# A change to a kernel

A Trainium2 kernel in raw Bass. Each change is traced through the code before it is run; then its result is given, and at the end why.

## The inputs

From the reference program:

~~~python
D_MODEL = 1024
BATCH = 1
SEQ = 256
DEPTH = 1
HEAD_DIM = 64
N_MOBA_HEADS = 6
N_DIFF_HEADS = 6
N_SB_HEADS = 6
DIFF_QK_DIM = HEAD_DIM // 2
MOBA_BLOCK = 256
MOBA_TOPK = 3
MOBA_Q_CHUNK = 64
Q_BLOCK = 128
D_FF = 2816
N_BRANCH = 3
LN_EPS = 1e-5
SUBLN_EPS = 1e-5
MOBA_W = N_MOBA_HEADS * HEAD_DIM
DIFF_QK_W = N_DIFF_HEADS * 2 * DIFF_QK_DIM
DIFF_V_W = N_DIFF_HEADS * HEAD_DIM
SB_W = N_SB_HEADS * HEAD_DIM
IN_SIZES = (MOBA_W, MOBA_W, MOBA_W, DIFF_QK_W, DIFF_QK_W, DIFF_V_W, SB_W, SB_W, SB_W, N_BRANCH * D_MODEL)
N_IN = 3 * MOBA_W + 2 * DIFF_QK_W + DIFF_V_W + 3 * SB_W + N_BRANCH * D_MODEL
F32 = jnp.float32
DEPTH_2 = 2
N_A_LAYERS = DEPTH_2 // 2
N_B_LAYERS = DEPTH_2 - N_A_LAYERS
CONV_WIDTH = 3
N_HEADS = 16
HEAD_DIM_2 = D_MODEL // N_HEADS
N_KV_GROUPS = 4
HEADS_PER_GROUP = N_HEADS // N_KV_GROUPS
CMP_BLOCK = 32
CMP_STRIDE = 16
CMP_HIDDEN = 4 * HEAD_DIM_2
SEL_BLOCK = 64
N_SELECT = 16
WINDOW = 512
N_KV_SLOTS = 6
QUERY_CHUNK = 32
EPS = 1e-6
def setup_inputs(seed=0):
    out = dict(first_inputs(seed))
    for name, value in second_inputs(seed + 1).items():
        if name != "x":
            out[name + "_2"] = value
    return out
def setup_inputs(seed=0):
    import zlib
    import numpy as np
    out = dict(_drawn_inputs(seed))
    spreads = {}
    factors = {'b_gate': 8.0,
     'diff_lambda': 3.325,
     'diff_subln_g': 8.0,
     'ffn_norm_2': 3.505,
     'kv_norm_2': 8.0,
     'cmp_pos_2': 2.876,
     'cmp_b1_2': 41.066,
     'k_norm_2': 8.0,
     'q_norm_2': 8.0}
    for name, (base, spread) in spreads.items():
        noise = np.random.default_rng([zlib.crc32(name.encode()), seed]).standard_normal(out[name].shape)
        drawn = base * np.exp(spread * noise) if base else spread * noise
        out[name] = __import__('jax').numpy.asarray(drawn.astype(out[name].dtype))
    for name, factor in factors.items():
        out[name] = (out[name] * factor).astype(out[name].dtype)
    return out
~~~

## The kernel

This version passes the check below. Parts that the changes do not touch are left out, as marked.

~~~python
from contextlib import ExitStack
import concourse.bass as bass
from concourse import mybir
F32 = mybir.dt.float32
F32R = mybir.dt.float32r
BF16 = mybir.dt.bfloat16
ALU = mybir.AluOpType
ACT = mybir.ActivationFunctionType
AX = mybir.AxisListType
P = 128
D = 1024
KC = D // P
S = 256
NT = S // P
# ... lines 15 to 45 left out
def two_block_kernel(nc, t, out):
# ... lines 47 to 50 left out
    with ExitStack() as ctx:
# ... lines 52 to 83 left out
        X_PLACES = [(0, 0, bank[4]), (1, 0, bank[5]), (0, 1, bank[6]), (1, 1, bank[7])]
        MERGED_FIRST = [(0, 0, bank[6]), (1, 0, bank[7]), (0, 1, bank[0]), (1, 1, bank[1])]
        qk, v_mix, _, oT_hi, oT_lo, gates, b_gate, prob, probT, far, tmp, o_norm = layer_memory([
# ... lines 87 to 129 left out
        _, hT_hi, hT_lo, silu, h = layer_memory([
# ... lines 131 to 133 left out
        conv_v, conv_a, conv_c, conv_y, _, yT_hi, yT_lo, conv_b = layer_memory([
# ... lines 135 to 142 left out
        loaded_x = [[sem(f"loaded_x{i}_{half}") for half in range(2)] for i in range(NT)]
# ... lines 144 to 178 left out
        merged = sem("merged")
# ... lines 180 to 302 left out
        def normed_at(n, tt, which=None):
# ... lines 304 to 308 left out
        MOBA, DIFF, STICK = range(3)
        QKV = {"q, k of moba": ([(0, 256), (256, 256)], 4, 0), "k of moba, q of diff": ([(512, 256), (1152, 256)], 4, 4),
# ... lines 311 to 314 left out
        TILES = [("v of moba, sb",), ("v of diff",), ("q, k of moba",), ("k of moba, q of diff",), ("q, k of diff",),
                 ("gate", MOBA, 0), ("gate", MOBA, 1), ("q, k of sb",), ("branch", MOBA, 0), ("branch", MOBA, 1),
                 ("k, v of sb",), ("gate", DIFF, 0), ("gate", DIFF, 1), ("branch", DIFF, 0), ("branch", DIFF, 1),
                 ("gate", STICK, 0), ("gate", STICK, 1), ("branch", STICK, 0), ("branch", STICK, 1)]
        MIX_SLABS = [(i, kh) for i, what in enumerate(TILES[:16]) for kh in range(1 if what[0] == "branch" else 2)]
# ... lines 320 to 324 left out
        DIFF_GATED = 14
        MOBA_GATED = MIX_SLABS.index((TILES.index(("gate", MOBA, 1)), 1))
# ... lines 327 to 331 left out
        def summed_at(u):
            return (u - 3) // 2 if u % 2 == 1 and (u - 3) // 2 // BC == DIFF else None
# ... lines 334 to 337 left out
        def pair_of(tile):
            if tile == len(TILES) - 1:
# ... lines 340 to 343 left out
        def ends(d):
            tile, kh = MIX_SLABS[d]
            return tile if kh == 1 or TILES[tile][0] == "branch" else None
        def branch_slab(b, half):
            return MIX_SLABS.index((TILES.index(("branch", b, half)), 0))
        def before(u):
            return u if u // HEADS == DIFF or u == 2 * HEADS else u - 1
# ... lines 351 to 358 left out
        SCORES = [[3, 4, 5], [0, 1, 2]]
# ... lines 360 to 378 left out
        def width_of(k):
            n = max(m for m in range(len(phases)) if first_slab[m] <= k)
            d = k - first_slab[n]
            narrow = phases[n] == MIXER and d < len(MIX_SLABS) and TILES[MIX_SLABS[d][0]][0] in ("v of diff", "branch")
# ... lines 383 to 385 left out
        def _(sp):
# ... lines 387 to 430 left out
            for n, kind in enumerate(phases):
                s0 = first_slab[n]
                if kind == FFN:
                    gate, up, down = ffn_weights(ffn_number[n])
                    def gate_up(j, kh):
                        def pieces(slot):
                            dst = raw[:, slot, :].rearrange("p (k n) -> p k n", k=4)
                            at = slice(256 * j, 256 * (j + 1))
                            return [(dst[:, :, 0:256], half_rows(gate, kh)[:, :, at]),
# ... lines 440 to 460 left out
                elif kind == MIXER:
                    w = t["w_in"][0]
                    for d, (tile, kh) in enumerate(MIX_SLABS):
                        what = TILES[tile]
# ... lines 465 to 468 left out
                        if what[0] == "gate":
                            c0 = GATE0 + what[1] * D + what[2] * 512
                            load(s0 + d, columns(w, kh, [(c0, 256), (c0 + 256, 256)]))
                        elif what[0] == "branch":
                            wb = t[("w_br_moba", "w_br_diff", "w_br_sb")[what[1]]][0]
                            src = wb[:, what[2] * 512:(what[2] + 1) * 512].rearrange("(k p) n -> p k n", p=P)
# ... lines 475 to 478 left out
                        else:
                            spans = QKV[what[0]][0]
                            load(s0 + d, columns(w, kh, spans, sum(c for _, c in spans)))
                    for d in range(KC // 2):
                        load(s0 + 32 + d, rows(t["w_out"][0], 2 * d))
                elif kind == CONV:
# ... lines 485 to 494 left out
                elif kind == KV:
# ... lines 496 to 509 left out
                elif kind == NSA:
# ... lines 511 to 527 left out
        def _(pool):
# ... lines 529 to 595 left out
        def _(act):
# ... lines 597 to 599 left out
                slot, width = k % SLOTS, width_of(k)
                act.wait_ge(arrived[slot], 32 * (k // SLOTS + 1))
                nc.scalar.activation(w_hi[:, slot, 0:width], raw[:, slot, 0:width], ACT.Copy).then_inc(high_ready, 1)
            highs = [0]
            def split_to(k):
                while highs[0] <= k:
                    split(highs[0])
                    highs[0] += 1
            def evacuate_input(index, order=TOKENS_FIRST, first=0):
                for place, (tt, q, src) in enumerate(order, first):
                    act.wait_ge(xT_psum, 4 * index + place + 1)
                    nc.scalar.activation(xT_hi[:, 4 * q:4 * q + 4, tt * P:(tt + 1) * P],
                                         src[:].rearrange("p (k m) -> p k m", k=4), ACT.Copy).then_inc(xT_high, 1)
            def norm(n, tiles=range(NT)):
                if has_rms(n):
                    for tt in tiles:
                        for half in range(2):
                            if phases[n] == KV:
                                act.wait_ge(summed, summed_before(n))
                            elif half == 0:
                                act.wait_ge(row_half, rows_before[n] + tt + 1)
                            elif has_ln(n):
                                act.wait_ge(normed, normed_at(n, tt, LN))
                            else:
                                act.wait_ge(summed, summed_before(n) + tt + 1)
                            at, total = slice(half * 512, (half + 1) * 512), (8, 14)[half] + tt
                            nc.scalar.activation(z_sb[:, tt, at], x_sb[:, tt, at], ACT.Square,
                                                 accum_out=stats[:, total:total + 1]).then_inc(squared, 1)
            def boundary(n):
                split_to(first_slab[n + 1] + 5 - tail(n))
                if n < last:
                    for tt in range(NT):
                        norm(n, [tt])
                        if tt == 1:
                            split_to(first_slab[n + 1] + 3)
                        evacuate_input(inputs_before(n + 1), TOKENS_FIRST[2 * tt:2 * tt + 2], 2 * tt)
                        if tt == 0 and has_ln(n):
                            split_to(first_slab[n + 1] + 3)
            def opening_part(kh, c, chunks, done):
                at = slice(512 * c, 512 * (c + chunks))
                nc.scalar.activation(w_hi[:, kh, at], raw[:, kh, at], ACT.Copy).then_inc(done, 1)
            nc.scalar.preload_act_table_set("silu_and_others")
            evacuate_input(0, X_PLACES[0:1])
            act.wait_ge(first_arrived, 32)
            opening_part(0, 0, 2, first_high)
            act.wait_ge(arrived[0], 32)
            opening_part(0, 2, 1, first_high)
            opening_part(0, 3, 1, high_ready)
            evacuate_input(0, X_PLACES[1:4], 1)
            act.wait_ge(second_arrived, 32)
            opening_part(1, 0, 2, second_high)
            act.wait_ge(arrived[1], 32)
            opening_part(1, 2, 2, high_ready)
            highs[0] = 2
            split_to(LEAD - 1)
            for n, kind in enumerate(phases):
                s0 = first_slab[n]
                if kind == MIXER:
                    def tile_out(tile):
                        what = TILES[tile]
                        if what[0] in QKV:
                            _, blocks, first = QKV[what[0]]
                            act.wait_ge(slab_used, s0 + MIX_SLABS.index((tile, 1)) + 1)
                            if what[0] == "k, v of sb":
                                nc.scalar.activation(v_mix[:, :, 2 * BW:2 * BW + 256], pair_of(tile)[1][:].rearrange("p (t n) -> p t n", t=NT),
                                                     ACT.Copy).then_inc(pair_read[tile % 2], 1)
                            for i in range(blocks // 2):
                                at, src = first + 2 * i, pair_of(tile)[i][:].rearrange("p (k m) -> p k m", k=2)
                                queries = min(2, max(0, 4 * BC + BC - at)) if at >= 4 * BC else 0
                                if 0 < queries < 2:
                                    nc.scalar.activation(qk[:, at:at + queries, :], src[:, 0:queries, :], ACT.Copy, scale=HD ** -0.5)
                                    at, src, queries = at + queries, src[:, queries:, :], 0
                                nc.scalar.activation(qk[:, at:first + 2 * i + 2, :], src, ACT.Copy,
                                                     scale=HD ** -0.5 if queries else 1.0).then_inc(pair_read[tile % 2], 1)
                    def sigmoids(tile):
                        what = TILES[tile]
                        if what[0] == "gate" and what[2] == 1:
# ... lines 677 to 683 stand in the diff
                            act.wait_ge(gate_sum, 4 * b + 2 * half + tt + 1)
                            nc.scalar.activation(g, g, ACT.Sigmoid).then_inc(gated, 1)
                    def logs_of(u):
                        p, z, k = prob[:, u % 2, :], bank[4 + u % 2][:, 0:BW], 3 * (u - 2 * HEADS)
                        act.wait_ge(scored, u + 1)
                        act.wait_ge(probT_psum, before(u))
                        nc.scalar.activation(p, z, ACT.Abs).then_inc(logs, 1)
                        act.wait_ge(logs, k + 1)
                        nc.scalar.activation(p, p, ACT.Exp, scale=-1.0).then_inc(logs, 1)
                        act.wait_ge(logs, k + 2)
                        nc.scalar.activation(p, p, ACT.Ln, bias=1.0).then_inc(logs, 1)
                    def weights_of(u):
                        b = u // HEADS
                        if b == STICK:
                            p = prob[:, u % 2, :]
                            act.wait_ge(score_read, u + 1)
                            nc.scalar.activation(p, p, ACT.Exp).then_inc(prob_ready, 1)
                            return
                        scale = HD ** -0.5 if b == MOBA else DIFF_SCALE
                        act.wait_ge(neg_ready, u + 1)
                        for m in range(1 if b == MOBA else 2):
                            side = u % 2 if b == MOBA else m
                            for i, at in enumerate((ROWS_A, ROWS_B)):
                                c = 2 * m + i
                                ins = nc.scalar.activation(prob[:, side, at], prob[:, side, at], ACT.Exp, scale=scale,
                                                           bias=head_max[:, u % 2, c:c + 1],
                                                           accum_out=head_sum[:, u % 2, c:c + 1])
                        ins.then_inc(exped, 1)
                    def transposed(u):
                        act.wait_ge(probT_psum, u + 1)
                        if u >= 2:
                            act.wait_ge(o_psum, u - 1)
                        nc.scalar.activation(probT[:, u % 2, :], bank[6][:, 0:BW], ACT.Copy).then_inc(probT_ready, 1)
                    def pair_out(p, src):
                        b = p // BC
                        if b > 0:
                            act.wait_ge(slab_used, s0 + branch_slab(b - 1, 1) + 1)
                        nc.scalar.activation(oT_hi[:, p % BC, :], src, ACT.Copy).then_inc(oT_high, 1)
                    def pair_begins(p):
                        act.wait_ge(o_psum, 2 * p + 2)
                        if p // BC != DIFF:
                            pair_out(p, bank[7][:, 0:S])
                            return
                        k = p - BC
                        act.wait_ge(oT_ready, p - 1)
                        nc.scalar.activation(o_of[p % 2], bank[7][:, 0:S], ACT.Copy).then_inc(o_copied, 1)
                        act.wait_ge(o_copied, k + 1)
                        nc.scalar.activation(ms_of[p % 2], o_of[p % 2], ACT.Square).then_inc(o_square, 1)
                    def pair_roots(p):
                        k = p - BC
                        act.wait_ge(o_spread, k + 1)
                        if k > 0:
                            act.wait_ge(o_normed, k)
                        nc.scalar.activation(o_root, ms_of[p % 2], ACT.Ln).then_inc(o_log, 1)
                        act.wait_ge(o_log, k + 1)
                        nc.scalar.activation(o_root, o_root, ACT.Exp, scale=-0.5).then_inc(o_rstd, 1)
                    def tiles(i, leave):
                        for d in ROUND[i]:
                            if ends(d) is not None:
                                leave(ends(d))
                    split_to(s0 + 2 + MIX_LEAD)
                    tile_out(TILES.index(("q, k of moba",)))
                    split_to(s0 + 4 + MIX_LEAD)
                    nc.scalar.preload_act_table_set("natural_log_exp_and_others")
                    weights_of(0)
                    split_to(s0 + 5 + MIX_LEAD)
                    tile_out(TILES.index(("k of moba, q of diff",)))
                    split_to(s0 + 7 + MIX_LEAD)
                    for u in range(3 * HEADS):
                        ended, behind = ended_at(u), normed_pair(u)
                        early = behind is not None and u >= 2 * HEADS
                        if early:
                            act.wait_ge(o_normed, behind - BC + 1)
                            pair_out(behind, o_of[behind % 2])
                        tiles(u + 1, tile_out)
                        transposed(u)
                        if u + 1 == 2 * HEADS:
                            logs_of(u + 1)
                            logs_of(u + 2)
                        if ended is not None and ended // BC == DIFF:
                            pair_begins(ended)
                        if u + 1 < 3 * HEADS:
# ... lines 766 to 771 stand in the diff
                            act.wait_ge(o_normed, LAST_NORM - BC + 1)
                            pair_out(LAST_NORM, o_of[LAST_NORM % 2])
                        if u > 0 and MOBA_GATED in ROUND[u]:
                            split_to(s0 + ROUND[u][-1] + MIX_LEAD)
# ... lines 776 to 784 stand in the diff
                            pair_roots(summed_at(u))
                        tiles(u + 1, sigmoids)
                        if u != 3 * HEADS - 2 and MOBA_GATED not in ROUND[u + 1]:
                            split_to(s0 + ROUND[u + 1][-1] + MIX_LEAD)
                    pair_begins(3 * BC - 1)
                    gate_half(STICK, 0)
                    split_to(s0 + 34)
                    evacuate_input(inputs_before(n) + 1, MERGED_FIRST[0:2])
                    gate_half(STICK, 1)
                    split_to(s0 + 35)
                    evacuate_input(inputs_before(n) + 1, MERGED_FIRST[2:4], 2)
                    boundary(n)
                if kind == CONV:
                    split_to(s0 + 4)
                    for half in range(2):
                        act.wait_ge(slab_used, s0 + 2 * half + 2)
                        for tt in range(NT):
                            nc.scalar.activation(conv_b[:, tt, 512 * half:512 * (half + 1)], bank[2 * half + tt][:], ACT.Copy)\
                                .then_inc(conv_b_ready, 1)
                        split_to(s0 + 5 + 2 * half)
                    for j in range(4):
                        k = s0 + 4 + 2 * j
                        split_to(k + LEAD)
                        act.wait_ge(slab_used, k + 2)
                        if j >= 2:
                            act.wait_ge(conv_v_ready, j - 1)
                        nc.scalar.activation(conv_c[:, j % 2, :], bank[4 * (j % 2)][:], ACT.Copy).then_inc(conv_c_ready, 1)
                        split_to(k + 1 + LEAD)
                        act.wait_ge(conv_y_ready, j + 1)
                        nc.scalar.activation(yT_hi[:, 2 * j:2 * j + 2, :], conv_y[:, j % 2, :].rearrange("p (k m) -> p k m", k=2),
                                             ACT.Copy).then_inc(yT_high, 1)
                    boundary(n)
                if kind == KV:
                    split_to(s0 + 4)
                    act.wait_ge(xc_zero, 1)
                    nc.scalar.activation(tokens_of(xc_hi)[:, :, GROUPS, 0:32:2], cols[:, POS:POS + 32].rearrange("p (a c) -> p a c", a=2),
                                         ACT.Copy).then_inc(xc_high, 1)
                    split_to(s0 + 5)
                    for tt in range(NT):
                        norm(n, [tt])
                    def keys_out(slot, used):
                        v = (v_sel, v_win)[slot]
                        act.wait_ge(slab_used, s0 + used)
                        for tt in range(NT):
                            nc.scalar.activation(key_sq[:, slot, tt, :], bank[2 * slot + tt][:, 0:S], ACT.Square).then_inc(key_squared, 1)
                        for tt in range(NT):
                            nc.scalar.activation(v[:, tt, :], bank[2 * slot + tt][:, S:2 * S], ACT.Copy).then_inc(values_ready, 1)
                    keys_out(0, 2)
                    split_to(s0 + 8)
                    act.wait_ge(slab_used, s0 + 5)
                    for kv in range(2):
                        for gp in range(2):
                            src = bank[4 + kv][HD * gp:HD * (gp + 1), :].rearrange("p (b m) -> p b m", b=2)
                            for on in range(2):
                                nc.scalar.activation(tokens_of(xc_hi)[HD * on:HD * (on + 1), kv, gp:GROUPS:2, 0:S - on], src[:, :, on:S],
                                                     ACT.Copy).then_inc(xc_high, 1)
                    split_to(s0 + 9)
                    keys_out(1, 6)
                    evacuate_input(inputs_before(n + 1), TOKENS_FIRST[0:2])
                    split_to(s0 + 10)
                    def hidden_out(kv):
                        act.wait_ge(slab_used, s0 + 8 + 2 * kv)
                        nc.scalar.activation(hid_row[:, kv, :], bank[6 + kv][0:CMP_ROWS, 0:CMP_HID], ACT.Copy).then_inc(hid_rows, 1)
                    def hidden_gelu(kv):
                        act.wait_ge(bias_ready, kv + 1)
                        for hb in range(2):
                            nc.scalar.activation(hid[:, kv, hb, :], hidden_of(kv, hb)[:, 0:GROUPS * 16], ACT.Gelu_apprx_tanh,
                                                 bias=cmp_bias[:, kv, hb:hb + 1]).then_inc(hid_ready, 1)
                    hidden_out(0)
                    evacuate_input(inputs_before(n + 1), TOKENS_FIRST[2:4], 2)
                    split_to(s0 + 11)
                    hidden_gelu(0)
                    hidden_out(1)
                    split_to(s0 + 12)
                    hidden_gelu(1)
                    split_to(s0 + 13)
                    act.wait_ge(cmp_psum, 1)
                    nc.scalar.activation(kc_sq[:], bank[6][0:GROUPS * 16, 0:HD], ACT.Square, accum_out=kc_ms[:, 0:1]).then_inc(kc_squared, 1)
# ... lines 863 to 966 left out
        def _(dve):
# ... lines 968 to 991 left out
            def add_output(n, tt, factor, y_at):
# ... lines 993 to 995 left out
                for half in range(2):
                    if tt == 1 and n == last and half == 0:
                        dve.wait_ge(last_half, 1)
                    elif tt == 1:
# ... lines 1000 to 1087 left out
            for n, kind in enumerate(phases):
                s0 = first_slab[n]
                if kind == MIXER:
                    def tile_out(tile):
                        what, src = TILES[tile], pair_of(tile)
                        if what[0] in QKV and QKV[what[0]][1] == 0:
                            dve.wait_ge(slab_used, s0 + MIX_SLABS.index((tile, 1)) + 1)
                            for tt in range(NT):
                                if what[0] == "v of moba, sb":
                                    nc.vector.tensor_copy(v_mix[:, tt, 2 * BW + 256:3 * BW], src[tt][:, BW:512])
                                c0 = 0 if what[0] == "v of moba, sb" else BW
                                nc.vector.tensor_copy(v_mix[:, tt, c0:c0 + BW], src[tt][:, 0:BW]).then_inc(pair_read[tile % 2], 1)
                        elif what[0] == "gate":
                            _, b, half = what
# ... lines 1102 to 1104 left out
                            if b > 0:
                                dve.wait_ge(merged, 4 * b)
# ... lines 1107 to 1110 left out
                        elif what[0] == "branch":
                            _, b, half = what
                            at = slice(half * 512, (half + 1) * 512)
                            dve.wait_ge(slab_used, s0 + branch_slab(b, half) + 1)
                            for tt in range(NT):
                                dve.wait_ge(gated, 4 * b + 2 * half + tt + 1)
                                y = z_sb[:, tt, at]
                                if b == MOBA:
                                    nc.vector.tensor_tensor(y, gates[:, tt, at], src[tt][:], ALU.mult).then_inc(merged, 1)
                                else:
                                    dve.wait_ge(merged, 4 * b)
                                    step(nc.vector.tensor_tensor(gates[:, tt, at], gates[:, tt, at], src[tt][:], ALU.mult))
                                    nc.vector.tensor_tensor(y, y, gates[:, tt, at], ALU.add).then_inc(merged, 1)
                            dve.wait_ge(merged, 4 * b + 2 * half + 2)
# ... lines 1125 to 1146 left out
                    def weights_of(u):
# ... lines 1148 to 1163 left out
                        if b == DIFF:
# ... lines 1165 to 1168 left out
                        if b == DIFF:
# ... lines 1170 to 1190 left out
                    diff_branch = TILES.index(("branch", DIFF, 0))
                    def tiles(i):
# ... lines 1193 to 1205 left out
                    for u in range(3 * HEADS):
# ... lines 1207 to 1211 left out
                        tiles(u + 1)
# ... lines 1213 to 1227 left out
                        if u == DIFF_GATED:
                            split_to(s0 + low_of(u, True))
                            tile_out(diff_branch)
                        if ended is not None and ended // BC != DIFF:
# ... lines 1232 to 1241 left out
                    tile_out(TILES.index(("branch", STICK, 0)))
                    split_to(s0 + 34)
                    tile_out(TILES.index(("gate", STICK, 1)))
                    evacuate_input(inputs_before(n) + 1, MERGED_FIRST[0:2])
                    tile_out(TILES.index(("branch", STICK, 1)))
# ... lines 1247 to 1354 left out
                if kind == NSA:
# ... lines 1356 to 1404 left out
                    def weigh(w):
                        pair, rest, branch = w // 4, (w // 2) % 2, 1 + w % 2
# ... lines 1407 to 1409 left out
                        gate = branch_gate[:].rearrange("p t (q g e r c) -> p t q g e r c", q=2, g=2, e=2, c=3)[:, :, pair, :, rest, :, branch]
                        nc.vector.tensor_tensor(sel_coef[:, w % 2, :, :].rearrange("p t (g r) -> p t g r", g=2),
                                                sel_sum[:, w % 2, :, :].rearrange("p t (g r) -> p t g r", g=2), gate, ALU.mult).then_inc(sel_weighed, 1)
# ... lines 1413 to 1470 left out
                    gate = branch_gate[:].rearrange("p t (h c) -> p t h c", c=3)[:, :, :, 0]
                    step(nc.vector.tensor_tensor(total, total, gate, ALU.mult))
# ... lines 1473 to 1569 left out
        def _(pe):
# ... lines 1571 to 1589 left out
            def project(n, s0, slabs, lhs_hi, lhs_lo, ready, second_free=None, behind_first=None):
                def part(d, tiles, known=False, between=None, halves=range(2)):
                    hi, lo = slab_view((s0 + d) % SLOTS, 2, D)
                    each = [(c, slice(tt * P, (tt + 1) * P), slice(half * 512, (half + 1) * 512), Y[tt][half][:])
                            for c in range(2) for tt in tiles for half in halves]
# ... lines 1595 to 1599 left out
                    for i, (c, toks, at, o) in enumerate(each):
                        if between and i == len(each) // 2:
                            between()
# ... lines 1603 to 1621 left out
                for tt in range(NT):
                    for d in range(first, slabs):
                        between = None
                        if tt == 0:
                            ready(d)
                        elif d == slabs - 1 and n < last:
                            between = lambda: next_input(n + 1, 0)
# ... lines 1629 to 1631 left out
                        else:
                            ins = part(d, [tt], tt == 1, between)
                        if tt == 1:
                            ins.then_inc(slab_used, 1)
                        elif d == slabs - 1:
                            ins.then_inc(y_ready, 1)
            def feature_slab(k, kh, banks, blocks):
                hi, lo = slab_view(k % SLOTS, 4, 512)
                pe.wait_ge(high_ready, k + 1)
                for c in range(4):
                    for fb in range(blocks):
                        at, o = slice(fb * P, (fb + 1) * P), banks[fb // 2][:, (fb % 2) * S:(fb % 2 + 1) * S]
# ... lines 1644 to 1647 left out
                for c in range(4):
                    for fb in range(blocks):
                        at, o = slice(fb * P, (fb + 1) * P), banks[fb // 2][:, (fb % 2) * S:(fb % 2 + 1) * S]
# ... lines 1651 to 1660 left out
            def slab_high(k, kh, width, at, dst, shared=False, tiles=range(NT), between=None):
                hi, lo = slab_view(k % SLOTS, 4, width)
                each = [(c, tt, slice(tt * P, (tt + 1) * P)) for c in range(4) for tt in tiles]
                pe.wait_ge(high_ready, k + 1)
                for c, tt, toks in each:
                    nc.tensor.matmul(dst(tt), xT_hi[:, 4 * kh + c, toks], hi[:, c, at], start=kh == 0 and c == 0 and not (shared and tt),
                                     stop=False, skip_group_check=True)
                if between:
                    between()
                for c, tt, toks in each:
                    nc.tensor.matmul(dst(tt), xT_lo[:, 4 * kh + c, toks], hi[:, c, at], start=False, stop=False, skip_group_check=True)
            def slab_low(k, kh, width, at, dst, tiles=range(NT)):
                hi, lo = slab_view(k % SLOTS, 4, width)
                pe.wait_ge(low_ready, k + 1)
                for c in range(4):
                    for tt in tiles:
                        ins = nc.tensor.matmul(dst(tt), xT_hi[:, 4 * kh + c, tt * P:(tt + 1) * P], lo[:, c, at], start=False,
                                               stop=kh == 1 and c == 3, skip_group_check=True)
                return ins
            def token_slab(k, kh, width, at, dst, shared=False, tiles=range(NT), between=None):
                slab_high(k, kh, width, at, dst, shared, tiles, between)
                return slab_low(k, kh, width, at, dst, tiles)
# ... lines 1683 to 1699 left out
            def gates_in(half, kh, tt):
                ins = token_slab(first_slab[CONV_AT] + 2 * half + kh, kh, 512, slice(0, 512), lambda tt: bank[2 * half + tt][:], tiles=[tt])
# ... lines 1702 to 1709 left out
            def x_input(place):
                tt, q, _ = X_PLACES[place]
# ... lines 1712 to 1720 left out
            def second_products():
# ... lines 1722 to 1729 left out
                slab_low(1, 1, 512, slice(0, 512), lambda tt: bank[tt][:]).then_inc(slab_used, 1)
            def busy(count):
                for _ in range(count):
# ... lines 1733 to 1755 left out
            for n, kind in enumerate(phases):
                s0 = first_slab[n]
                if kind == FFN:
                    f = ffn_number[n]
                    def gate_up(j, kh, tiles=range(NT)):
                        ins = token_slab(s0 + 2 * j + kh, kh, 512, slice(0, 512), lambda tt: bank[2 * (j % 2) + tt][:], tiles=tiles)
                        if NT - 1 in tiles:
# ... lines 1763 to 1791 left out
                            gate_up(j, 0)
                            hidden(j - 1)
                            if behind_kv(n) and j == 2:
                                pe.wait_ge(cmp_ready, 2)
                                transpose_keys(1, 6)
                            gate_up(j, 1)
                            return
                        if j == turned + 1:
                            pe.wait_ge(hT_ready, FT * f + j - 1)
                        if j >= turned + 2:
                            pe.wait_ge(up_joined, joined_before[n] + j - turned - 1)
                        if j == 3 and n == 0:
                            pe.wait_ge(cols_ready, 1)
                        if j == 3 and behind_kv(n):
                            pe.wait_ge(keys_ready, 2)
                        features(j, 0)
                        if j == turned:
                            hidden(j - 1)
                        features(j, 1)
                    def first_tiles(j, kh):
                        def work(tt):
                            gate_up(j, kh, [tt])
                            if (j, kh, tt) == (1, 0, 1):
                                hidden(0)
                        return work
                    if n == 0:
                        pe.wait_ge(xT_ready, 4)
                        second_products()
                        tile(1)
                    elif behind_kv(n):
                        for tt in range(NT):
                            pe.wait_ge(xT_ready, 4 * inputs_before(n) + 2 * tt + 2)
                            gate_up(0, 0, [tt])
                        transpose_hidden(1)
                        gate_up(0, 1)
                        compressed()
                        pe.wait_ge(key_normed, 2)
                        tile(1)
                    elif has_ln(n - 1) and has_rms(n - 1):
                        def high(kh, tt, between=None):
                            slab_high(s0 + 2 + kh, kh, 512, slice(0, 512), lambda tt: bank[2 + tt][:], tiles=[tt], between=between)
                        for tt in range(NT):
                            for kh in range(2):
                                pe.wait_ge(xT_ready, 4 * inputs_before(n) + 2 * tt + kh + 1)
                                gate_up(0, kh, [tt])
                            high(0, tt)
                            if tt == 0:
                                high(1, 0, lambda: next_input(n, 1))
                            else:
                                hidden(0)
                                high(1, 1)
                        for kh in range(2):
                            slab_low(s0 + 2 + kh, kh, 512, slice(0, 512), lambda tt: bank[2 + tt][:]).then_inc(slab_used, 1)
                    else:
                        by_token(n, [first_tiles(j, kh) for j in range(2) for kh in range(2)], 2 if not has_ln(n - 1) else 3)
                    def transpose_keys(slot, b):
                        for blk in range(2):
                            for tt in range(NT):
                                o = bank[b][:, blk * S + tt * P:blk * S + (tt + 1) * P]
                                ins = nc.tensor.transpose(o, key_n[:, slot, tt, blk * P:(blk + 1) * P], ident[:])
                        ins.then_inc(keyT_psum, 1)
                    for j in range(1, 3):
                        if j > 1:
                            tile(j)
                        if behind_kv(n) and j == 1:
                            pe.wait_ge(kc_normed, 1)
                            nc.tensor.transpose(bank[6][:, P:P + GROUPS * 16], kc_n[:], ident[0:GROUPS * 16, 0:GROUPS * 16]).then_inc(kcT_psum, 1)
                            pe.wait_ge(cmp_ready, 1)
                            transpose_keys(0, 7)
                        if n == 0 and j == 1:
                            pe.wait_ge(loaded_rows, 16 * 9)
                            nc.tensor.transpose(bank[7][:, 0:ROWS], z_sb[0:ROWS, 0, 0:P], ident[0:ROWS, 0:ROWS]).then_inc(cols_psum, 1)
                    for j in range(3, FT):
                        tile(j)
                    pe.wait_ge(up_joined, joined_before[n] + FT - 1 - token_tiles(n))
                    project(n, s0 + 2 * FT, FC // 2, hT_hi, hT_lo, lambda d: pe.wait_ge(hT_ready, FT * f + d + 1))
                if kind == MIXER:
# ... lines 1869 to 1877 stand in the diff
                            pe.wait_ge(low_ready, k + 1)
                            hi, lo = slab_view(k % SLOTS, BC, 512)
                            for c in range(BC):
                                for tt in range(NT):
                                    toks = slice(tt * P, (tt + 1) * P)
                                    ins = product(banks[tt][:], oT_hi[:, c, toks], oT_lo[:, c, toks], hi[:, c, :], lo[:, c, :],
                                                  c == 0, c == BC - 1)
                        else:
                            spans, blocks, _ = QKV[what[0]]
                            width = sum(c for _, c in spans)
                            if blocks:
                                ins = feature_slab(k, kh, banks, blocks)
                            if blocks == 2:
                                ins = token_slab(k, kh, width, slice(256, 512), lambda tt: banks[1][:, tt * 256:(tt + 1) * 256], True)
                            if blocks == 0:
                                ins = token_slab(k, kh, width, slice(0, width), lambda tt: banks[tt][:, 0:width], tiles=tokens)
                        if NT - 1 in tokens:
                            ins.then_inc(slab_used, 1)
                    def projected(name):
                        tile = TILES.index((name,))
                        pe.wait_ge(pair_read[tile % 2], pair_reads(tile) + 2)
                    def head_rows(u, m=0):
                        b, hd = u // HEADS, u % HEADS
                        rows_at = slice(HD * (hd % 2) + 32 * m, HD * (hd % 2) + 32 * m + (32 if b == DIFF else HD))
                        return qk[rows_at, 2 * BC * b + hd // 2, :], qk[rows_at, 2 * BC * b + BC + hd // 2, :]
                    def two_maps(u):
                        if before(u) > 0:
                            pe.wait_ge(score_read, before(u))
                        for m in range(2):
                            dst, (q, key) = bank[4 + m], head_rows(u, m)
                            nc.tensor.matmul(dst[:, ROWS_A], q[:, 0:P], key[:, 0:P], start=True, stop=True)
                            ins = nc.tensor.matmul(dst[:, ROWS_B], q[:, P:S], key, start=True, stop=True)
                        ins.then_inc(scored, 1)
                    def two_heads(u):
                        if before(u + 1) > 0:
                            pe.wait_ge(score_read, max(before(u), before(u + 1)))
                        heads = [(bank[4 + e], *head_rows(u + e)) for e in range(2)]
                        masked = u // HEADS == STICK
                        for dst, q, key in heads:
                            nc.tensor.matmul(dst[:, ROWS_B], q[:, P:S], key, start=True, stop=not masked, skip_group_check=masked)
                        for dst, q, key in heads:
                            ins = nc.tensor.matmul(dst[:, ROWS_A], q[:, 0:P], key[:, 0:P], start=not masked, stop=not masked, skip_group_check=masked)
                            if not masked:
                                ins.then_inc(scored, 1)
                        if masked:
                            for dst, q, key in heads:
                                o = dst[:].rearrange("p (r m) -> p r m", m=S)[:, :, 0:P]
                                nc.tensor.matmul(o, ident_b[:], near[:].unsqueeze(1).to_broadcast([P, 2, P]), start=False, stop=True,
                                                 skip_group_check=True).then_inc(scored, 1)
                    def transpose_weights(u):
                        side = 0 if u // HEADS == DIFF else u % 2
                        pe.wait_ge(prob_ready, u + 1)
                        if u > 0:
                            pe.wait_ge(probT_ready, u)
                        for i in range(3):
                            ins = nc.tensor.transpose(bank[6][:, i * P:(i + 1) * P], prob[:, side, i * P:(i + 1) * P], ident[:])
                        ins.then_inc(probT_psum, 1)
                    def pair_outputs(p):
                        b, hd = p // BC, 2 * (p % BC)
                        pe.wait_ge(probT_ready, 2 * p + 2)
                        if hd == 0:
                            for name in (["v of moba, sb"], ["v of diff"], ["k, v of sb"])[b]:
                                projected(name)
                        if p > 0 and (p - 1) // BC == DIFF:
                            pe.wait_ge(o_spread, p - BC)
                        elif p > 0:
                            pe.wait_ge(oT_ready, p)
                        halves = [bank[7][HD * e:HD * (e + 1), :] for e in range(2)]
                        values = [[v_mix[:, tt, b * BW + (hd + e) * HD:b * BW + (hd + e + 1) * HD] for tt in range(NT)] for e in range(2)]
                        for e in range(2):
                            nc.tensor.matmul(halves[e][:, 0:S], values[e][0], probT[:, e, 0:S], start=True, stop=False, skip_group_check=True)
                        for e in range(2):
                            nc.tensor.matmul(halves[e][:, P:S], values[e][1], probT[:, e, S:S + P], start=False, stop=True,
                                             skip_group_check=True).then_inc(o_psum, 1)
                    def square_sums(p):
                        pe.wait_ge(o_square, p - BC + 1)
                        nc.tensor.matmul(bank[7][:, S:2 * S], same_head[:], ms_of[p % 2], start=True, stop=True).then_inc(o_sums, 1)
# ... lines 1955 to 1961 left out
                    for u in range(3 * HEADS):
# ... lines 1963 to 1967 left out
                        if u % 2 == 1 and (u - 3) // 2 // BC == DIFF:
# ... lines 1969 to 1981 left out
                        elif u == 2 * HEADS - 1:
                            two_heads(u + 1)
                        elif hd == 0 or u == 2:
                            two_heads(u + 2)
                    first_input = 4 * (inputs_before(n) + 1)
                    slab(ROUND[-1][0], between=lambda: pair_outputs(3 * BC - 1))
                    for d in ROUND[-1][1:-1]:
                        slab(d)
                    pe.wait_ge(merged, 10)
                    transpose_input(z_sb, MERGED_FIRST[0:2])
                    slab(ROUND[-1][-1])
                    def second_half():
                        pe.wait_ge(merged, 12)
# ... lines 1995 to 2019 left out
                if kind == KV:
                    def keys_values(d, slot, kh, tt):
                        ins = token_slab(s0 + d, kh, 512, slice(0, 512), lambda tt: bank[2 * slot + tt][:], tiles=[tt])
# ... lines 2023 to 2054 left out
                if kind == NSA:
# ... lines 2056 to 2075 left out
                    def queries_at(j, kh, tt):
                        pe.wait_ge(xT_ready, 4 * inputs_before(n) + 2 * tt + kh + 1)
                        ins = token_slab(s0 + 2 * j + kh, kh, 512, slice(0, 512), lambda tt: bank[Q_IN[j][tt]][:], tiles=[tt])
                        if tt == NT - 1:
                            ins.then_inc(slab_used, 1)
                        elif kh == 1:
# ... lines 2082 to 2094 left out
                    def scores(w):
# ... lines 2096 to 2099 left out
                        banks = [bank[i] for i in SCORES[w % 2]]
                        for b in range(3):
                            blocks = 4 if b == 0 else 2
                            o = banks[b][:].rearrange("p (r m) -> p r m", r=blocks)[:, :, (S - P) * (b > 0):]
                            nc.tensor.matmul(o, ident_b[:], causal[:].unsqueeze(1).to_broadcast([P, blocks, P]), start=True, stop=False,
                                             skip_group_check=True)
                        for tt, i in SCORE_ORDER:
# ... lines 2107 to 2110 left out
                            ins = nc.tensor.matmul(banks[b][:, at], query(g, r, tt), key, start=False, stop=True, skip_group_check=True)
# ... lines 2112 to 2216 left out
~~~

## The check

Each version is built for the chip and then run in the instruction-level simulator with its race detector on. The run must end, and the outputs must be finite and agree with the reference within bounds. A version can fail by a data race, a semaphore race, a deadlock, NaN or inf, wrong values, a read of memory that it has not written, or a refusal by the build. The simulator fills memory that was never written with NaN and refuses most reads of bytes that still belong to an earlier tile. The race detector takes semaphore waits and drains, with what follows from them, as order. Queue order serves between TensorE's matmuls and transposes, except in the row-tile case below; on another engine it does not order a compute instruction's write after an earlier compute instruction's read, whatever the distance. It also counts as data races, when nothing orders them, two engines on one PSUM bank and 32-partition quadrant, reads included; two matmuls from different row tiles of one tiling mode into one bank and quadrant; and two Pool instructions in which different Q7 cores both read or both write the same 16 partitions, the cores being counted from each operand's start partition. A wait on an engine's compute instruction covers its earlier compute instructions. Most reads of SBUF or PSUM bytes last written under another tensor's name are refused, padding included.

## Change 1, to the kernel above

~~~diff
--- before.py
+++ after.py
@@ -677,7 +677,7 @@
                             if what[1] != DIFF:
                                 for half in range(2):
                                     gate_half(what[1], half)
-                            nc.scalar.preload_act_table_set("natural_log_exp_and_others")
+                                nc.scalar.preload_act_table_set("natural_log_exp_and_others")
                     def gate_half(b, half):
                         for tt in range(NT):
                             g = gates[:, tt, half * 512:(half + 1) * 512]
@@ -766,6 +766,10 @@
                             weights_of(u + 1)
                         if u == LAST_NORMED:
                             pair_roots(LAST_NORM)
+                        if u == DIFF_GATED:
+                            for half in range(2):
+                                gate_half(DIFF, half)
+                            nc.scalar.preload_act_table_set("natural_log_exp_and_others")
                         if 2 * HEADS + 1 < u + 2 < 3 * HEADS:
                             logs_of(u + 2)
                         if u == LAST_NORMED:
@@ -776,9 +780,6 @@
                         if behind is not None and not early:
                             act.wait_ge(o_normed, behind - BC + 1)
                             pair_out(behind, o_of[behind % 2])
-                        if u == DIFF_GATED:
-                            for half in range(2):
-                                gate_half(DIFF, half)
                         if ended is not None and ended // BC != DIFF:
                             pair_begins(ended)
                         if summed_at(u) is not None and u != LAST_NORMED:
@@ -1869,9 +1870,17 @@
                     def slab(d, tokens=range(NT), between=None):
                         tile, kh = MIX_SLABS[d]
                         what, k, banks = TILES[tile], s0 + d, pair_of(tile)
-                        if kh == 0 and 2 <= tile < len(TILES) - 1:
+                        behind_branch = kh == 0 and what[0] == "gate" and TILES[tile - 2][0] == "branch"
+                        if kh == 0 and 2 <= tile < len(TILES) - 1 and not behind_branch:
                             pe.wait_ge(pair_read[tile % 2], pair_reads(tile))
-                        if what[0] == "gate":
+                        if behind_branch:
+                            _, b, half = TILES[tile - 2]
+                            for tt in range(NT):
+                                pe.wait_ge(merged, 4 * b + 2 * half + tt + 1)
+                                slab_high(k, kh, 512, slice(0, 512), lambda tt: banks[tt][:], tiles=[tt],
+                                          between=between if tt == NT - 1 else None)
+                            ins = slab_low(k, kh, 512, slice(0, 512), lambda tt: banks[tt][:])
+                        elif what[0] == "gate":
                             ins = token_slab(k, kh, 512, slice(0, 512), lambda tt: banks[tt][:], between=between)
                         elif what[0] == "branch":
                             pe.wait_ge(oT_ready, BC * (what[1] + 1))
~~~

### Trace

1. The diff, hunk by hunk.
 - ACT `sigmoids`: `preload_act_table_set` moves under `if what[1] != DIFF`, so the DIFF tile no longer emits a preload there.
 - ACT head loop: at `u == DIFF_GATED` (14), two `gate_half(DIFF, half)` calls plus a preload now come after `weights_of(15)` and before `logs_of(16)`. Involved are `gates`, `gate_sum` and `gated`.
 - ACT head loop: the old pair of `gate_half(DIFF, half)` calls, further down in the same iteration, is removed.
 - PE `slab`: for some gate tiles with kh 0, the `pair_read` wait gives way to per-token waits on `merged`, and the high products go token by token. Involved are the two banks of `pair_of(tile)`, `merged`, `high_ready`, `low_ready` and `slab_used`.

2. Preload in `sigmoids`. The tiles reaching it have half 1: tile 6 (MOBA) and tile 12 (DIFF). For MOBA the emitted sequence is the same as before: two halves, then the preload. For DIFF the call at tile 12 emits nothing now, and its preload sits after the moved sigmoids. The Trainium skill's ScalarE page says that a function outside the active set yields garbage, and that a back-end pass puts a load before each activation needing one. The older code already ran DIFF sigmoids with the log/exp set preloaded, so the functions do not depend on these calls. The new preload names the set used by the Abs, Exp and Ln of `logs_of(16)`, which are next. No data is touched.

3. Does each DIFF sigmoid still follow its sum? `gate_half` does `act.wait_ge(gate_sum, 4 * b + 2 * half + tt + 1)`. With b = 1 the waits are 5, 6 for half 0 and 7, 8 for half 1. Each then applies Sigmoid in place to one [128, 512] slice and increments `gated`. Those waits move with the calls. Each call remains once, so `gated` gains four for DIFF, in the same order: 5, 6, 7, 8. DVE's `branch` waits `4 * b + 2 * half + tt + 1` on `gated`, also 5 to 8. The pairing holds.

4. Can the earlier `gate_half` close a cycle? What moves behind the gates is `logs_of(16)` and possibly a `pair_out` or `split_to`. The question is whether the sums 5 to 8 need any of these.
 - `logs_of(16)` produces log values for head 16. ACT's own `weights_of(15)`, issued before, already waits `score_read` 16, so DVE has consumed head 15's logs, produced in iteration 13. On ACT, head 16's result is first asked by `weights_of(16)` in iteration 15.
 - PE's `transpose_weights(15)` needs `prob_ready` 16, raised by `weights_of(15)`, which still precedes the gates. Scores of later heads wait on `score_read` of earlier heads, not on gates.
 - DVE runs `tiles(u + 1)` before its own `if u == DIFF_GATED` block, and `tile_out(diff_branch)` in that block waits for `gated`. The old order had to have sums 5 to 8 available in the same ACT iteration. The DVE lines 1213 to 1227 are left out; a wait there on logs of head 16 would sit after `tiles(15)`, so the sums would not be behind it if tile 12 is among rounds up to 15.

5. The `pair_out(behind, ...)` near the removed block has `not early`. At u = 14, `early` is true for any pair behind, since 14 >= 12; that copy is at the head of the iteration and stays before the gates. The `LAST_NORMED` copy feeds `oT_hi`, which the branch tiles 13 and 14 read, not the gate tiles. Gate tiles 11 and 12 read `xT_hi`, `xT_lo`, and precede the branches in `TILES`. The `split_to` tied to `MOBA_GATED` concerns an earlier round, and the end-of-iteration split follows the gates in both versions. No dependency found from the sums to the delayed work.

6. Which tiles are `behind_branch`? The list is 8, 9 for branches MOBA 0, 1; 10 for k, v of sb; 11, 12 gates DIFF; 13, 14 branches DIFF; 15, 16 gates STICK. Tile 5 looks at tile 3, and 6 at tile 4: false. Tile 11 looks at 9: true. Tile 12 looks at 10: false, so its `pair_read` wait stays, which matters as ACT reads tile 10. Tile 15 looks at 13 and 16 looks at 14: true for both. The lookup cannot wrap, since gates start at 5.

7. Bank reuse at tile 11. The unpacked `_, b, half` is (MOBA, 1). The waits are `merged` 3 for tt 0 and 4 for tt 1. DVE's MOBA branch reads `src[tt][:]` in the multiply that itself increments `merged`: half 0 gives 1, 2, half 1 gives 3, 4. So 3 means that bank tt 0 has been read, and 4 that bank tt 1 has. PE may write bank 0 of the pair while DVE reads the other; these are distinct banks, so the PSUM page's bank-and-quadrant rule is met.

8. Tiles 15 and 16. Here b = DIFF. Tile 15 waits 5 and 6, tile 16 waits 7 and 8. DVE first does `step(... gates[:, tt, at], src[tt][:], ALU.mult)`, then the add that increments `merged`. The bank read is the earlier DVE instruction, and a wait on the later one covers it. Is 5 perhaps reachable by another increment? Every printed increment of `merged` is on DVE, in branch order, four per branch, and PE's later waits 10 and 12 agree with that count. These increments, all on DVE compute instructions, leave no ambiguous wait.

9. Removed `pair_read` waits. Their increments are unchanged, so tile 13's count, and that of `projected`, remain as built. Could two engines' increments to `pair_read[1]` become unordered? The ACT increments for tile 7 are before tile 9's retained wait; later ones on that semaphore come from DVE. For `pair_read[0]`, ACT's last is tile 10, closed by tile 12's retained wait. For the branch tiles the increment itself is in left-out lines.

10. Products in the new path. `slab_high(..., tiles=[tt])` starts each bank with `start` at kh 0, c 0, `shared` False: one start per bank, each before all that bank's other products. `slab_low` follows both with `start=False`, and `stop` is False for kh 0. The parameter `tt` of the lambda takes `dst(tt)`, so no late binding occurs. The kh 1 slab goes through `token_slab` as before. `ins` is the last low matmul, so `slab_used` gets its single increment after all reads.

11. `between` is called once, for tt 1, after that token's first high pass. Previously it came after both tokens' first pass. Its work is now preceded by `merged` instead of `pair_read`; `merged` trails the bank read only by the add, whose inputs are `y` and `gates` on DVE, after a wait on `merged` 4 that earlier branches satisfy. That add needs nothing from `between`.

12. Weighing: the new accesses read no new bytes, and sums regroup only by bank with the same terms. The riskiest new access is PE's start matmul into bank tt of tiles 11, 15 and 16, closed by `pe.wait_ge(merged, 4 * b + 2 * half + tt + 1)`. A residual doubt is a cycle through unseen DVE lines around u = 14, for which the printed order gives no support. The forecast is a pass.

Verdict before the run: it passes the check (chance of passing: 88 in 100).

### Result

The version passed the check. It also gave the right result on a Trainium2 chip.

## Why change 1 passed

A near version deadlocked:

~~~text
DeadlockException: Deadlock detected!
simulate(): machine quiescent with 20 timeline(s) still parked — deadlock:
  core 0 I-1525: parked on SemWait { wait: SyncWait { sync_type: semaphore, id: 137, ant_name: Some("o_psum"), wait_mode: sem_ge_imm, wait_value: Some(18), wait_reg: None }, receive_overhead_ns: 4 }
  core 0 I-276: parked on SemWait { wait: SyncWait { sync_type: semaphore, id: 108, ant_name: Some("slab_used"), wait_mode: sem_ge_imm, wait_value: Some(63), wait_reg: None }, receive_overhead_ns: 0 }
[cut]
~~~

From that version to this one:

~~~diff
--- before.py
+++ after.py
@@ -1878,5 +1878,6 @@
                             for tt in range(NT):
                                 pe.wait_ge(merged, 4 * b + 2 * half + tt + 1)
-                                slab_high(k, kh, 512, slice(0, 512), lambda tt: banks[tt][:], tiles=[tt])
+                                slab_high(k, kh, 512, slice(0, 512), lambda tt: banks[tt][:], tiles=[tt],
+                                          between=between if tt == NT - 1 else None)
                             ins = slab_low(k, kh, 512, slice(0, 512), lambda tt: banks[tt][:])
                         elif what[0] == "gate":
~~~

The most exposed point is the new `behind_branch` path, which replaces `token_slab(..., between=between)`. PE's closing code calls `slab(ROUND[-1][0], between=lambda: pair_outputs(3 * BC - 1))`. That callback is the only printed place where the last pair's output products are issued. With six heads, three pairs per branch, the pair is 8; its two `then_inc(o_psum, 1)` bring `o_psum` from 16 to 18.

ACT then runs `pair_begins(3 * BC - 1)`, which waits `2 * p + 2` = 18. The near version's `slab_high` call dropped `between`, so those products were never issued, and its message shows a wait on `o_psum` for 18. The wait on `slab_used` for 63 is likely a consequence. That `ROUND[-1][0]` is a `behind_branch` slab follows from the message and the two-line difference; `ROUND` itself is not printed.

The line that keeps it right is `between=between if tt == NT - 1 else None`: one call. It follows a wait on `merged` of at most 8 for the STICK gates, counts made by DIFF branches that do not need pair 8.

The banks stay safe too: `merged` rises only after DVE has read `src[tt]`. The rule comes from the code: an optional callback carrying required work must run exactly once on every path that a call passing it takes.

The trace in hindsight. The forecast was right. Steps 7, 8 and 11 decided it: bank reuse closes on `merged` (3 and 4, 5 and 6, 7 and 8), and `between` runs once. Step 11 never named the callback, `pair_outputs(3 * BC - 1)`, nor its `o_psum` count of 18, the one thing the near version lost. Steps 4 and 5 rested on left-out DVE lines and on the unprinted rounds and `LAST_NORMED`; step 9 left the branch-tile increments unseen. The pass settles the doubt in step 12 about a cycle around u = 14 for this version.

To carry over. When a new branch in a helper replaces a path that took a callback, find what each caller passes, count the semaphore increments inside it, and check that the new path runs it exactly once, behind waits that do not depend on it.
